# A change to a kernel

A Trainium2 kernel in raw Bass. Each change is traced through the code before it is run; then its result is given, and at the end why.

## The inputs

From the reference program:

~~~python
D_MODEL = 1024
BATCH = 1
SEQ = 512
DEPTH = 1
MIX_WIDTH = D_MODEL
GMLP_WIDTH = MIX_WIDTH // 2
RWKV_WIDTH = MIX_WIDTH - GMLP_WIDTH
HEAD_DIM = 64
GMLP_HEADS = GMLP_WIDTH // HEAD_DIM
RWKV_HEADS = RWKV_WIDTH // HEAD_DIM
CHUNK = 128
DECAY_LORA = 32
ICLR_LORA = 32
GATE_LORA = 96
RWKV_PROJ = 3 * RWKV_WIDTH + DECAY_LORA + ICLR_LORA + GATE_LORA
IN_WIDTH = 2 * GMLP_WIDTH + RWKV_PROJ
N_GROUPS = 4
EXPERTS_PER_GROUP = 8
N_EXPERTS = N_GROUPS * EXPERTS_PER_GROUP
TOP_K = 2
EXPERT_HIDDEN = 512
MOE_BLOCK = 128
RMS_EPS = 1e-6
LN_EPS = 1e-5
GN_EPS = 64e-5
DEPTH_2 = 2
PLE_DIM = 256
N_EVEN = (DEPTH_2 + 1) // 2
N_ODD = DEPTH_2 // 2
SSD_HEADS = 16
SSD_HEAD_DIM = 64
SSD_INNER = SSD_HEADS * SSD_HEAD_DIM
SSD_GROUPS = 2
SSD_HPG = SSD_HEADS // SSD_GROUPS
SSD_STATE = 128
SSD_CONV = 4
SSD_CHUNK = 128
SSD_XBC = SSD_INNER + 2 * SSD_GROUPS * SSD_STATE
SC_DIM = 1024
SC_CONV = 3
MIX_IN = SSD_INNER + SSD_XBC + SSD_HEADS + 3 * SC_DIM
MIX_OUT = SSD_INNER + SC_DIM
def setup_inputs(seed=0):
    out = dict(first_inputs(seed))
    for name, value in second_inputs(seed + 1).items():
        if name != "x":
            out[name + "_2"] = value
    return out
def setup_inputs(seed=0):
    import zlib
    import numpy as np
    out = dict(_drawn_inputs(seed))
    spreads = {}
    factors = {'ada_b': 4.974,
     'norm1_g': 3.462,
     'gmlp_ln_w': 7.621,
     'gmlp_ln_b': 29.05,
     'gmlp_bs': 3.46,
     'rwkv_w2': 6.962,
     'rwkv_a0': 2.727,
     'rwkv_k_k': 26.138,
     'rwkv_k_a': 5.449,
     'rwkv_gn_w': 27.071,
     'rwkv_gn_b': 46.335,
     'norm2_g': 3.524,
     'router_group_b': 8.0,
     'router_expert_b': 22.628,
     'ssd_conv_b_2': 8.0,
     'ssd_d_2': 4.399,
     'ssd_norm_w_2': 29.595,
     'b_qkv_2': 8.0,
     'attn_sinks_2': 8.0,
     'b_o_2': 5.052,
     'b_ple_gate_2': 8.0}
    for name, (base, spread) in spreads.items():
        noise = np.random.default_rng([zlib.crc32(name.encode()), seed]).standard_normal(out[name].shape)
        drawn = base * np.exp(spread * noise) if base else spread * noise
        out[name] = jnp.asarray(drawn.astype(out[name].dtype))
    for name, factor in factors.items():
        out[name] = (out[name] * factor).astype(out[name].dtype)
    return out
~~~

## The kernel

This version passes the check below. Parts that the changes do not touch are left out, as marked.

~~~python
from contextlib import ExitStack
import numpy as np
import concourse.bass as bass
from concourse import mybir
ALU = mybir.AluOpType
ACT = mybir.ActivationFunctionType
AX = mybir.AxisListType
F32 = mybir.dt.float32
I32 = mybir.dt.int32
F32R = mybir.dt.float32r
P = 128
SEQ = 512
D = 1024
KT = D // P
NCH = SEQ // P
HD = 64
LEVELS = 7
RAW = 4
RING = 8
UNIT = 2048
# ... lines 21 to 29 left out
FT = FF // P
# ... lines 31 to 109 left out
    def mat(group, key, layer, columns, k0=0, nk=KT):
# ... lines 111 to 114 left out
    def halves(name, lo):
        for j in range(2):
            mat((name, j), "w_in", 0, cols(lo + 256 * j, lo + 256 * j + 256))
# ... lines 118 to 167 left out
SPLIT_NO = {i: n for n, i in enumerate(SPLIT_UNITS)}
# ... lines 169 to 171 left out
GROUPS = [q for g in dict.fromkeys(p[0] for p in PLAN) if g[0] != "ada"
          for q in ([(*g, h) for h in range({"zv": 2, "ple_w": 4}[g[0]])] if g[0] in ("zv", "ple_w") else [g])]
GROUP_NO = {g: i for i, g in enumerate(GROUPS)}
# ... lines 175 to 197 stand in the diff
    a += [("da_t",), ("last",)]
# ... lines 199 to 212 left out
AUX = aux_plan()
AUX_NO = {name: i for i, name in enumerate(AUX)}
# ... lines 215 to 234 left out
        self.eng, self.sem, self.n = eng, sem, 0
# ... lines 236 to 241 left out
def build(nc, x_t, params, w_dense, p_t, w_moe, out_t, stop=None):
    ctx = ExitStack()
    with ctx:
# ... lines 245 to 249 left out
        sem = Named(nc, ctx)
# ... lines 251 to 255 left out
        mod = sb("mod", 48)
# ... lines 257 to 261 left out
        psA = ctx.enter_context(nc.psum_tensor("psA", [P, 4, 512], F32))
        ident, ones, blk = (masks[:, P * i:P * i + P] for i in range(3))
        strict_u = masks[:, 3 * P:4 * P]
        pair = masks[:, 3 * P:5 * P].rearrange("p (a t) -> p a t", a=2)
        level = [masks[:, (5 + i) * P:(6 + i) * P] for i in range(LEVELS)]
        FOUR = gain[:, 28:29]
        def pc(name, j=None, n=1):
            lo, w = PCOL[name]
            return par[:, lo:lo + w] if j is None else par[:, lo + j:lo + j + n]
        def flat(lo, n):
            return arena[:, lo:lo + n]
        def area(lo, tiles):
            return arena[:, lo:lo + tiles * SEQ].rearrange("p (k t) -> p k t", k=tiles)
        X, H, SQA, YC = area(0, 8), area(4096, 8), area(8192, 8), area(22528, 8)
        XF, SQAF = flat(0, 4096), flat(8192, 4096)
        o = 12288
        A, C, E, KK, R, K, V = (area(4096 + 2048 * i, 4) for i in range(7))
        AF, CF, EF, KKF, RF, KF, VF = (flat(4096 + 2048 * i, 2048) for i in range(7))
        LO = area(o + 14336, 3)
        sp = o + 14336 + 1536
# ... lines 282 to 288 stand in the diff
        HEADS = LO[:, 1, :]
        HEADS2 = flat(31744, 512)
# ... lines 291 to 293 left out
        AR = flat(10240, 4096).rearrange("p (a j c t) -> p j c a t", a=2, j=4, c=4)
        def ring_of(u, nk, nco):
            lo = (u % RAW) * UNIT
            return ring[:, lo:lo + nk * nco].rearrange("p (k n) -> p k n", k=nk)
        def bank(name):
            return psA[:, AUX_NO[name] % 4, :]
        def dbank(group):
            return psD[:, GROUP_NO[group] % 2, :, :]
        def ready(eng, name):
            eng.wait_ge(sem("aux_ready"), AUX_NO[name] + 1)
        def freed(name):
            return sem(f"aux_free{AUX_NO[name] % 4}")
        def group_ready(eng, group):
            eng.wait_ge(sem("units_done"), last_unit(("zv",) if group[0] == "zv" else group) + 1)
# ... lines 308 to 311 left out
        def parts_of(u, nk, nco):
            lo = 2 * (SPLIT_NO[u] % 2) * UNIT
# ... lines 314 to 322 left out
        class Ahead:
# ... lines 324 to 329 left out
            def enter(self, group):
                self(last_unit(("zv",) if group[0] == "zv" else group) + 1)
# ... lines 332 to 339 left out
        LORAS = [(("lora_wa",), 64, 0), (("lora_g",), 96, 2)]
# ... lines 341 to 353 stand in the diff
        pair_rows = nc.dram_tensor("pair_rows", (2 * SEQ, D), F32, kind="Internal").ap()
# ... lines 355 to 362 left out
        at = [0]
        def take_small(n, *shape):
            lo = at[0]
# ... lines 366 to 968 left out
        DT = [flat(21504 + 512 * i, 512) for i in range(8)]
        SELH = flat(21504, 2048).rearrange("p (h t) -> p h t", h=16)
        GB = [flat(25600 + 512 * i, 512) for i in range(4)]
# ... lines 972 to 991 left out
        SIG, PT_P = area(12288, 8), parts(24576, 25600, 2)
        PLE = area(16384, 8)
# ... lines 994 to 1002 left out
        ATS = flat(26880, 64 * 8)
# ... lines 1004 to 1562 left out
        def second_tensor(pe, aux, filled, dense, colsum, weights, product, tile_of, spread_stat):
# ... lines 1564 to 1686 left out
            for layer in range(2):
# ... lines 1688 to 1741 left out
                for half in range(2):
                    for j in GATE_TILES[half]:
                        dense(("gu", layer, j), xr, at=("gu", layer) if j == 0 else None)
                    for j in range(4):
                        dense(("down", layer, half, j),
                              lambda k: (HID_P[0][:, k % HS, :], HID_P[1][:, k % HS, :]),
                              at=("hid", layer) if j == 0 else None, order=lambda k, half=half: FT // 2 * half + k)
# ... lines 1749 to 1752 left out
        def finish(sp_):
            parts_ = 4 if stop is None else 1
            n = XF.shape[1] // parts_
            for i in range(parts_):
                sp_.wait_ge(sem("result"), i + 1)
                sp_.dma_start(out_t[:, n * i:n * i + n], XF[:, n * i:n * i + n]).then_inc(sem("stored"), 16)
            sp_.wait_ge(sem("stored"), 16 * parts_)
        @block.sync
        def _(sp_):
            sp_.dma_start(XF, x_t).then_inc(sem("x_in"), 16)
            sp_.dma_start(par[:, :], params).then_inc(sem("par_in"), 16)
            sp_.dma_start(WA2, w_dense[len(PLAN) + 1][:, 512:1024]).then_inc(sem("par_in"), 16)
            def load(i):
                _, nk, nco, _ = PLAN[i]
                if i >= RAW:
                    if i - RAW in SPLIT_NO:
                        sp_.wait_ge(sem("w_lo"), SPLIT_NO[i - RAW] + 1)
                    else:
                        sp_.wait_ge(sem("units_done"), i - RAW + 1)
                lo = (i % RAW) * UNIT
                sp_.dma_start(ring[:, lo:lo + nk * nco], w_dense[i, :, 0:nk * nco])\
                   .then_inc(sem(f"ring_full{i % RAW}"), 16)
# ... lines 1775 to 1781 stand in the diff
                        at = g1_at if n == 0 else g2_at
                        sp_.wait_ge(sem("units_done"), last_unit(("zu", h)) + 1)
                        sp_.dma_start(ring[:, at:at + UNIT], w_dense[len(PLAN) + n]).then_inc(sem(f"gm{n + 1}_in"), 16)
# ... lines 1785 to 1794 left out
        def _(pool):
# ... lines 1796 to 1825 left out
            def heads_map(dst):
                for c in range(NCH):
                    rows_ = slice(32 * c, 32 * c + 32)
                    step(pool.tensor_copy(dst[rows_].rearrange("p (h d) -> p h d", h=8),
# ... lines 1830 to 1842 stand in the diff
            if stop == 2:
# ... lines 1844 to 1846 left out
        def _(act):
# ... lines 1848 to 1853 left out
            def cut(n):
# ... lines 1855 to 1859 left out
                act.activation(parts_of(u, nk, nco)[0], ring_of(u, nk, nco), ACT.Copy).then_inc(sem("w_hi"), 1)
            ahead = Ahead(cut)
            ahead.limit = last_unit(("zu", 1))
            def x_hi(dst, src, **kw):
                act.activation(dst, src, ACT.Identity if kw else ACT.Copy, **kw).then_inc(sem("x_hi"), 1)
# ... lines 1865 to 1867 left out
            def mod_row(c, j, at, dst):
                n_ = ("mr", c, j)
                ready(act, n_)
                act.activation(dst[:, 256 * at:256 * at + 256], bank(n_)[:, 0:256], ACT.Copy)\
                   .then_inc(freed(n_), 1)
# ... lines 1873 to 1886 left out
            def halves(name, h, buf, first):
                ahead.enter((name, h))
                group_ready(act, (name, h))
                for b in range(2):
                    n = first + 2 * h + b
                    act.activation(buf[:, 2 * h + b, :], dbank((name, h))[:, b, :], ACT.Identity,
                                   scale=gain[:, 8 + n:9 + n]).then_inc(sem("shift_a"), 1)
                ahead.leave((name, h))
            def lora(g, w, i, n):
                ahead.enter(g)
                group_ready(act, g)
                act.activation(LO[0:w, i, :], dbank(g)[0:w, 0, :], ACT.Identity,
                               scale=gain[0:w, 8 + n:9 + n]).then_inc(sem("shift_a"), 1)
                ahead.leave(g)
            halves("k", 0, K, 4)
            halves("k", 1, K, 4)
            act.wait_ge(sem("kk_raw"), 1)
# ... lines 1904 to 1910 stand in the diff
                ready(act, ("wl", j))
                act.activation(C[:, j, :], bank(("wl", j)), ACT.Sigmoid, bias=pc("w0", j))\
                   .then_inc(freed(("wl", j)), 1)
            for j in range(4):
                ready(act, ("al", j))
# ... lines 1916 to 1924 stand in the diff
            act.activation(CF, CF, ACT.Exp, scale=DECAY).then_inc(sem("decay_exp"), 1)
# ... lines 1926 to 1934 stand in the diff
                act.activation(VTOK[:, 2 * h:2 * h + 2, :], dbank(("zv", h)), ACT.Gelu_apprx_tanh)\
                   .then_inc(group_freed(("zv", h)), 1)
            ahead.leave(("zv", 1))
            root(small[:, 48:52])
            group_ready(act, ("zu", 1))
            for h in range(2):
# ... lines 1941 to 1972 stand in the diff
            ahead(last_unit(("w_out", 0)))
# ... lines 1974 to 1983 left out
        def _(dve):
            step = Steps(dve, sem("dve_step"))
            asked = [0]
            def inv_sqrt(ins, ap):
                asked[0] += 1
                ins.then_inc(sem("root_in"), 1)
# ... lines 1990 to 1998 left out
            def take(name, ins):
                ins.then_inc(freed(name), 1)
                dve.wait_ge(freed(name), AUX_NO[name] // 4 + 1)
# ... lines 2002 to 2029 left out
            step(dve.tensor_tensor(mod[:, 0:16], MODC, pc("ada_b", 0, 16), ALU.add))
# ... lines 2031 to 2037 left out
            def halves(name, h, buf, first):
                ahead.enter((name, h))
                for b in range(2):
                    j, n = 2 * h + b, first + 2 * h + b
                    shifted[0] += 1
                    dve.wait_ge(sem("shift_a"), shifted[0])
                    dve.scalar_tensor_tensor(buf[:, j, 1:SEQ], dbank((name, h))[:, b, 0:SEQ - 1], pc("mu_r", n),
                                             buf[:, j, 1:SEQ], ALU.mult, ALU.add).then_inc(sem("shift_b"), 1)
                dve.wait_ge(sem("shift_b"), shifted[0])
                dve.nop().then_inc(group_freed((name, h)), 1)
                ahead.leave((name, h))
            def lora(g, w, i, n):
                ahead.enter(g)
                shifted[0] += 1
                dve.wait_ge(sem("shift_a"), shifted[0])
                dve.scalar_tensor_tensor(LO[0:w, i, 1:SEQ], dbank(g)[0:w, 0, 0:SEQ - 1],
                                         pc("mu_r", n)[0:w], LO[0:w, i, 1:SEQ], ALU.mult, ALU.add)\
                   .then_inc(sem("shift_b"), 1)
                dve.wait_ge(sem("shift_b"), shifted[0])
                dve.nop().then_inc(group_freed(g), 1)
                ahead.leave(g)
# ... lines 2059 to 2066 left out
            for j in range(4):
                ins = dve.tensor_scalar(KK[:, j, :], K[:, j, :], pc("k_k", j), None, ALU.mult)
# ... lines 2069 to 2075 left out
            for j in range(4):
                dve.wait_ge(freed(("al", j)), AUX_NO[("al", j)] // 4 + 1)
# ... lines 2078 to 2092 stand in the diff
            cum = EF.rearrange("p (g t) -> p g t", t=P)
            step(dve.tensor_scalar(half, cum[:, :, P - 1], 0.5, None, ALU.mult))
# ... lines 2095 to 2097 left out
            step(dve.tensor_copy(gv[:, :, 3:4], hv[:, :, 3:4]))
            step(dve.tensor_tensor(cum, cum, half.unsqueeze(2).to_broadcast([P, 16, P]), ALU.subtract))
# ... lines 2100 to 2115 stand in the diff
                   .then_inc(sem("ar"), 1)
# ... lines 2117 to 2127 stand in the diff
            for m in range(4):
                step(dve.bn_stats(st6[:, 6 * m:6 * m + 6], VTOK[:, m, :]))
# ... lines 2130 to 2133 left out
            for m in range(4):
                step(dve.scalar_tensor_tensor(VTOK[:, m, :], VTOK[:, m, :], agg[:, 2 * m:2 * m + 1], LN_W,
# ... lines 2136 to 2145 stand in the diff
                    dve.wait_ge(sem("gm2_in"), 16)
                    for h in range(2):
# ... lines 2148 to 2211 stand in the diff
                if c < NCH - 1:
                    n_ = ("st", c)
# ... lines 2214 to 2221 left out
                    take(n_, dve.tensor_tensor(t1v, psv, blkb, ALU.mult))
                    if c > 0:
# ... lines 2224 to 2235 stand in the diff
            by_chunk()
# ... lines 2237 to 2245 stand in the diff
                ready(dve, n_)
                take(n_, dve.tensor_tensor(YC[:, 4 + j, :], YC[:, 4 + j, :], bank(n_), ALU.mult))
# ... lines 2248 to 2269 left out
        def _(pe):
            done_aux = [0]
            def aux(name):
                n = done_aux[0]
                assert AUX[n] == name, (AUX[n], name)
                done_aux[0] += 1
                if n >= 4:
                    pe.wait_ge(sem(f"aux_free{n % 4}"), n // 4)
                return psA[:, n % 4, :]
            def filled(mm):
                mm.then_inc(sem("aux_ready"), 1)
# ... lines 2281 to 2336 left out
            def modulation(c, j, unit):
                out = aux(("mr", c, j))
                u, nk, nco = UNITS_OF[("ada", unit)][0]
                loaded(pe, u)
                w = ring_of(u, nk, nco)
                at = PCOL["c"][0]
                for k in range(KT):
                    mm = pe.matmul(out[32 * (k % 4):32 * (k % 4) + 32, 0:256], par[:, at + k:at + k + 32], w[:, k, :],
                                   start=(k < 4), stop=(k >= 4))
                mm.then_inc(sem("units_done"), 1)
                filled(pe.matmul(out[96:128, 256:257], par[:, at:at + 32], pc("c", 0), start=True, stop=True))
            def to_column(name, row, n, last):
                out = aux(name)
                pe.wait_ge(freed(last), AUX_NO[last] // 4 + 1)
                for i in range(n):
                    mm = pe.matmul(out[:, i:i + 1], row[:, P * i:P * i + P], FOUR, start=True, stop=True)
                filled(mm)
            pe.wait_ge(sem("consts"), 1)
# ... lines 2355 to 2372 left out
            def by_head(name, src, signal):
                out = aux(name)
                for j in range(4):
                    pe.wait_ge(sem(signal), j + 1 if signal == "gn_sq" else 1)
# ... lines 2377 to 2385 left out
            dense(("k", 1), hr)
# ... lines 2387 to 2393 stand in the diff
                filled(pe.matmul(aux(("al", j)), WA2[32:64, P * j:P * j + P], LO[32:64, 0, :], start=True, stop=True))
# ... lines 2395 to 2397 left out
            for j in range(4):
                pe.wait_ge(sem("rk"), j + 1)
# ... lines 2400 to 2405 stand in the diff
                    if i == 0:
                        pe.wait_ge(group_freed(("zv", b)), GROUP_NO[("zv", b)] // 2)
# ... lines 2408 to 2416 left out
            def mix_tokens(k):
                out = aux(("gm", k))
                pe.wait_ge(sem("ws_causal"), 1)
# ... lines 2420 to 2424 left out
            pe.wait_ge(sem("bk"), 8)
            for c in range(NCH):
# ... lines 2427 to 2432 left out
                pe.wait_ge(sem("ar"), 8)
                for nm, src in (("ab", A), ("ak", K)):
                    for q in range(4):
                        out = aux((nm, c, q))
                        hp = slice(HD * (q % 2), HD * (q % 2) + HD)
                        for i in range(2):
                            j = 2 * (q // 2) + i
                            mm = pe.matmul(out[:, 256 * i:256 * i + 256].rearrange("p (a t) -> p a t", a=2),
                                           src[hp, j, tk], AR[hp, j, c, :, :], start=True, stop=True)
# ... lines 2442 to 2479 stand in the diff
                for h in range(8):
# ... lines 2481 to 2483 left out
                                  start=True, stop=False, skip_group_check=True)
# ... lines 2485 to 2494 stand in the diff
                filled(mm)
# ... lines 2496 to 2498 left out
                pe.wait_ge(freed(("sa", c)), AUX_NO[("sa", c)] // 4 + 1)
                for h in range(8):
                    j, hp = h // 2, slice(HD * (h % 2), HD * (h % 2) + HD)
# ... lines 2502 to 2510 stand in the diff
                        ts_ = slice(P * j, P * j + P)
# ... lines 2512 to 2517 stand in the diff
                filled(pe.matmul(aux(("gnm", j)), blk, V[:, j, :], start=True, stop=True))
# ... lines 2519 to 2525 stand in the diff
            for h in range(4):
# ... lines 2527 to 2557 left out
~~~

## The check

Each version is built for the chip and then run in the instruction-level simulator with its race detector on. The run must end, and the outputs must be finite and agree with the reference within bounds. A version can fail by a data race, a semaphore race, a deadlock, NaN or inf, wrong values, a read of memory that it has not written, or a refusal by the build. The simulator fills memory that was never written with NaN and refuses most reads of bytes that still belong to an earlier tile.

## Change 1, to the kernel above

~~~diff
--- before.py
+++ after.py
@@ -175,23 +175,17 @@
 def aux_plan():
     a = [("mr", 0, 0), ("mr", 0, 1), ("ss", 1)] + [("mr", 0, j) for j in range(2, 8)] + [("kn",)]
     a += [("wl", j) for j in range(4)] + [("al", j) for j in range(4)]
-    a += [("ks", j) for j in range(4)] + [("bon", j) for j in range(4)]
+    a += [("ks", j) for j in range(4)] + [("bon", j) for j in range(4)] + [("lp", o) for o in range(2)]
     for c in range(NCH):
         a += [("bt", c), ("kt", c), ("vt", c)]
         a += [("ab", c, q) for q in range(4)] + [("ak", c, q) for q in range(4)]
-        for lv in range(LEVELS):
-            a += [("u", c, lv, q) for q in range(2)]
-            if 1 <= lv <= 4:
-                a += [("mr", c + 1, lv - 1)]
-            if lv > 0:
-                for q in range(2):
-                    if lv < LEVELS - 1:
-                        a += [("xn", c, lv, q)]
-                    a += [("xt", c, lv, q)]
-                if lv in (2, 4):
-                    a += [("mo", c, lv // 2 - 1)]
         g0, g1 = ([("gm", 2 * c)], [("gm", 2 * c + 1)]) if c < 2 else ([], [])
-        a += [("u0", c)] + g0 + [("sa", c)] + g1 + [("y", c)] + ([("st", c)] if c < NCH - 1 else [])
+        more = c < NCH - 1
+        a += [("u0", c)] + [("u", c, 5, q) for q in range(2)] + [("mr", c + 1, 0)]
+        a += [(n, c, 5, q) for q in range(2) for n in ("xn", "xt")] + [("mr", c + 1, 1)]
+        a += [("u", c, 6, q) for q in range(2)] + [("mo", c, 0), ("mr", c + 1, 2)]
+        a += [("xt", c, 6, q) for q in range(2)] + g0 + [("sa", c)] + g1 + [("y", c), ("mr", c + 1, 3)]
+        a += ([("st", c)] if more else []) + [("mo", c, 1)]
     a += [("gnm", j) for j in range(4)] + [("gnv",)] + [("gns", j) for j in range(4)] + [("gg", j) for j in range(4)]
     a += [("ss", 2), ("sb", 2), ("lg",), ("lt",)] + [("ht", m, h) for m in range(4) for h in range(2)] + [("rank",), ("idx",)]
     a += [("comb", k) for k in range(4)]
@@ -282,7 +276,7 @@
         BTK, KTK, VTK, UU, SAS = (flat(sp + 512 * i, 512) for i in range(5))
         ST, T2 = flat(sp + 2560, 512), flat(sp + 3072, 512)
         VTOK = area(sp + 2816, 4)
-        T1, RK_T = flat(sp, 512), area(sp, 4)
+        T1, RK_T = flat(sp, 512), area(sp + 2816, 4)
         WA2 = flat(sp + 2048, 512)
         NORM, NORM_C = flat(32512, P), flat(sp + 2560, 512)
         LN_W, LN_B = flat(sp, 512), flat(sp + 512, 512)
@@ -341,13 +335,21 @@
         VTMP = flat(sp, 2048)
         DECAY = -float(np.exp(-0.5))
         MODC = psD[:, 1, 1, 0:16]
-        LM = [CF[:, 0:1024], flat(o + 14336, 1024)]
+        LM = {5: CF[:, 0:1024], 6: flat(19456, 1024)}
         UI = CF[:, 1024:2048]
+        LOW, INV, STEP = CF[:, 0:1024], CF[:, 1024:2048], flat(sp + 2048, 256)
+        INV_T = flat(o + 14336, 1024)
         MROW0, MROW = flat(sp, 2048), small
         H_P = parts(o + 3 * 2048, o + 5 * 2048, 8)
         YC_P = parts(o, 4096, 8)
-        XI, XT = EF[:, 0:1024], EF[:, 1024:2048]
-        AB, AK = (flat(18432 + 2048 * i, 2048).rearrange("p (h a t) -> p h a t", h=8, a=2) for i in range(2))
+        XI, XT = flat(24576, 1024), flat(25600, 1024)
+        AB = flat(18432, 1024).rearrange("p (h t) -> p h t", h=8)
+        AK = flat(20480, 2048).rearrange("p (h a t) -> p h a t", h=8, a=2)
+        def diagonal(t, b):
+            return t[32 * b:32 * b + 32].rearrange("p (j o t) -> p o j t", j=4, o=2)[:, :, :, 32 * b:32 * b + 32]
+        def inverse_of(c, b):
+            return INV_T[32 * b:32 * b + 32].rearrange("p (o c j i) -> p o c j i", o=2, c=NCH, j=4)[:, :, c]
+        FILLED = [(XI, 32, 64, 0, 32), (XI, 96, P, 64, 96), (XT, 0, 32, 32, 64), (XT, 64, 96, 96, P), (XT, 0, 64, 64, P)]
         BLOCKS = N_EXP + MAX_OVER
         X0_P = parts(14336, 27648, 8)
         token_rows = nc.dram_tensor("token_rows", (SEQ, D), F32, kind="Internal").ap()
@@ -1775,7 +1777,7 @@
             for i in range(N_FIRST):
                 load(i)
                 if i == last_unit(("zu", 1)):
-                    sp_.wait_ge(sem("ar"), 4)
+                    sp_.wait_ge(sem("ar"), 8)
                     sp_.dma_start(flat(sp, 1024), w_dense[len(PLAN)][:, 1024:2048]).then_inc(sem("x_in"), 16)
                 if i == last_unit(("zu", 1)) + RAW:
                     for n, h in ((1, 0), (0, 1)):
@@ -1830,13 +1832,24 @@
                                           ident[rows_, 32 * c:32 * c + 8].unsqueeze(2).to_broadcast([32, 8, HD])))
             heads_map(HEADS)
             pool.nop().then_inc(sem("consts"), 1)
+            pool.wait_ge(sem("ar"), 4)
+            step(pool.memset(INV, 0.0))
+            pool.memset(INV[:, 0:1024:33], 1.0).then_inc(sem("consts"), 1)
+            group_ready(pool, ("zu", 1))
+            pool.memset(flat(24576, 2048), 0.0).then_inc(sem("consts"), 1)
             pool.wait_ge(sem("gm1_in"), 16)
             ws = G1[:, 0:1024].rearrange("p (h t) -> p h t", h=8)
             pool.affine_select(out=ws, in_=ws, compare_op=ALU.is_ge, fill=0.0, base=0,
                                pattern=[[0, 8], [1, P]], channel_multiplier=-1).then_inc(sem("ws_causal"), 1)
-            ready(pool, ("y", 1))
-            heads_map(HEADS2)
-            pool.nop().then_inc(sem("ws_causal"), 1)
+            for c in range(NCH - 1):
+                ready(pool, ("sa", c))
+                for t, p0, p1, t0, t1 in FILLED:
+                    step(pool.memset(t[p0:p1].rearrange("p (h t) -> p h t", h=8)[:, :, t0:t1], 0.0))
+                pool.nop().then_inc(sem("consts"), 1)
+                if c == 1:
+                    ready(pool, ("y", 1))
+                    heads_map(HEADS2)
+                    pool.nop().then_inc(sem("ws_causal"), 1)
             if stop == 1:
                 return
             moe_pool(pool, step)
@@ -1904,7 +1917,7 @@
             act.activation(EF, KKF, ACT.Square).then_inc(sem("kk_sq"), 1)
             lora(("lora_wa",), 64, 0, 12)
             act.wait_ge(sem("shift_b"), 5)
-            act.activation(LO[0:32, 0, :], LO[0:32, 0, :], ACT.Tanh).then_inc(sem("lora_w"), 1)
+            act.activation(LO[0:32, 0, :], LO[0:32, 0, :], ACT.Tanh).then_inc(sem("lora_act"), 1)
             halves("r", 0, R, 0)
             root(NORM)
             for j in range(4):
@@ -1916,9 +1929,6 @@
                 act.activation(A[:, j, :], bank(("al", j)), ACT.Sigmoid, bias=pc("a0", j))\
                    .then_inc(freed(("al", j)), 1)
             halves("r", 1, R, 0)
-            halves("v", 0, V, 8)
-            halves("v", 1, V, 8)
-            ready(act, ("bon", 3))
             act.wait_ge(sem("cum"), 1)
             act.activation(VTMP, EF, ACT.Exp, scale=DECAY).then_inc(sem("decay_exp"), 1)
             act.wait_ge(sem("cum"), 2)
@@ -1926,9 +1936,11 @@
             act.wait_ge(sem("decay_exp"), 1)
             act.activation(EF, EF, ACT.Exp, scale=-DECAY).then_inc(sem("decay_exp"), 1)
             act.activation(gain[:, 32:48], gain[:, 48:64], ACT.Exp, scale=DECAY).then_inc(sem("chunk_gain"), 1)
+            halves("v", 0, V, 8)
+            halves("v", 1, V, 8)
             lora(("lora_g",), 96, 2, 13)
             act.wait_ge(sem("shift_b"), 14)
-            act.activation(LO[0:96, 2, :], LO[0:96, 2, :], ACT.Sigmoid).then_inc(sem("lora_g"), 1)
+            act.activation(LO[0:96, 2, :], LO[0:96, 2, :], ACT.Sigmoid).then_inc(sem("lora_act"), 1)
             ahead.enter(("zv", 0))
             for h in range(2):
                 group_ready(act, ("zv", h))
@@ -1941,32 +1953,39 @@
                 act.activation(YC[:, 2 * h:2 * h + 2, :], dbank(("zu", h)), ACT.Gelu_apprx_tanh)\
                    .then_inc(group_freed(("zu", h)), 1)
             for c in range(NCH):
+                act.wait_ge(sem("consts"), c + 3)
+                act.wait_ge(sem("lm"), 1)
+                for b in range(4):
+                    ins = act.activation(diagonal(XT, b), inverse_of(c, b), ACT.Copy)
+                ins.then_inc(sem("xt_in"), 1)
                 for nm, buf in (("bt", BTK), ("kt", KTK), ("vt", VTK)):
                     ready(act, (nm, c))
                     if c > 0:
                         ready(act, ("st", c - 1))
                     act.activation(buf, bank((nm, c)), ACT.Copy).then_inc(freed((nm, c)), 1)
-                for lv in range(LEVELS):
+                ready(act, ("u0", c))
+                act.activation(UU, bank(("u0", c)), ACT.Copy).then_inc(freed(("u0", c)), 1)
+                for lv in (5, 6):
                     for q in range(2):
                         ready(act, ("u", c, lv, q))
                         act.activation(UI[:, 512 * q:512 * q + 512], bank(("u", c, lv, q)), ACT.Copy)\
                            .then_inc(freed(("u", c, lv, q)), 1)
-                    if 1 <= lv <= 4:
-                        n = lv - 1
-                        if lv == 3:
-                            ready(act, ("mo", c, 0))
-                        mod_row(c + 1, n, n % 2, MROW)
-                ready(act, ("u0", c))
-                act.activation(UU, bank(("u0", c)), ACT.Copy).then_inc(freed(("u0", c)), 1)
+                    if lv == 5:
+                        mod_row(c + 1, 0, 0, MROW)
+                        mod_row(c + 1, 1, 1, MROW)
+                    else:
+                        ready(act, ("mo", c, 0))
+                        mod_row(c + 1, 2, 0, MROW)
                 ready(act, ("sa", c))
                 act.activation(SAS, bank(("sa", c)), ACT.Copy).then_inc(freed(("sa", c)), 1)
                 ready(act, ("y", c))
                 act.activation(V[:, :, P * c:P * c + P],
                                bank(("y", c)).rearrange("p (j t) -> p j t", j=4), ACT.Copy)\
                    .then_inc(freed(("y", c)), 1)
+                mod_row(c + 1, 3, 1, MROW)
             for j in range(4):
                 act.wait_ge(sem("gn_c"), j + 1)
-                act.activation(C[:, j, :], E[:, j, :], ACT.Square).then_inc(sem("gn_sq"), 1)
+                act.activation(C[:, j, :], A[:, j, :], ACT.Square).then_inc(sem("gn_sq"), 1)
             root(NORM)
             act.wait_ge(sem("y_halves"), 2)
             ahead.limit = N_FIRST - 1
@@ -2078,15 +2097,6 @@
                 step(dve.tensor_scalar(T1, A[:, j, :], pc("k_a", j), gain[:, 24 + j:25 + j],
                                        ALU.mult, ALU.add))
                 step(dve.tensor_tensor(K[:, j, :], K[:, j, :], T1, ALU.mult))
-            halves("r", 1, R, 0)
-            for j in range(4):
-                dve.scalar_tensor_tensor(RK_T[:, j, :], R[:, j, :], pc("r_k", j), K[:, j, :],
-                                         ALU.mult, ALU.mult).then_inc(sem("rk"), 1)
-            for j in range(4):
-                ready(dve, ("ks", j))
-                take(("ks", j), dve.tensor_tensor(KK[:, j, :], KK[:, j, :], bank(("ks", j)), ALU.mult))
-                step(dve.tensor_tensor(A[:, j, :], A[:, j, :], KK[:, j, :], ALU.mult))
-            halves("v", 0, V, 8)
             for j in range(4):
                 step(dve.tensor_tensor_scan(E[:, j, :], reset[:, :], C[:, j, :], 0.0, ALU.mult, ALU.add))
             half = small[:, 64:80]
@@ -2100,16 +2110,20 @@
             dve.nop().then_inc(sem("cum"), 1)
             step(dve.tensor_tensor(CF, EF, CF, ALU.subtract))
             dve.nop().then_inc(sem("cum"), 1)
-            halves("v", 1, V, 8)
+            halves("r", 1, R, 0)
+            for j in range(4):
+                ready(dve, ("ks", j))
+                take(("ks", j), dve.tensor_tensor(KK[:, j, :], KK[:, j, :], bank(("ks", j)), ALU.mult))
+                step(dve.tensor_tensor(A[:, j, :], A[:, j, :], KK[:, j, :], ALU.mult))
+            for j in range(4):
+                dve.scalar_tensor_tensor(RK_T[:, j, :], R[:, j, :], pc("r_k", j), K[:, j, :],
+                                         ALU.mult, ALU.mult).then_inc(sem("rk"), 1)
+            halves("v", 0, V, 8)
             arr = [AR[:, j, :, 1, :] for j in range(4)]
             ara = [AR[:, j, :, 0, :] for j in range(4)]
             def cv(t, j):
                 return t[:, j, :].rearrange("p (c t) -> p c t", c=4)
             vt = VTMP.rearrange("p (k t) -> p k t", k=4)
-            dve.wait_ge(sem("decay_exp"), 1)
-            for j in range(4):
-                dve.tensor_tensor(arr[j], arr[j], cv(vt, j), ALU.mult).then_inc(sem("ar"), 1)
-            lora(("lora_g",), 96, 2, 13)
             dve.wait_ge(sem("decay_exp"), 2)
             for j in range(4):
                 dve.scalar_tensor_tensor(ara[j], ara[j], -1.0, cv(C, j), ALU.mult, ALU.mult)\
@@ -2117,11 +2131,40 @@
             dve.wait_ge(sem("decay_exp"), 3)
             for j in range(4):
                 dve.tensor_tensor(A[:, j, :], A[:, j, :], E[:, j, :], ALU.mult).then_inc(sem("bk"), 1)
+            dve.wait_ge(sem("rk"), 4)
+            for j in range(4):
                 dve.tensor_tensor(K[:, j, :], K[:, j, :], E[:, j, :], ALU.mult).then_inc(sem("bk"), 1)
+            for j in range(4):
+                dve.tensor_tensor(arr[j], arr[j], cv(vt, j), ALU.mult).then_inc(sem("ar"), 1)
             dve.wait_ge(sem("bk"), 8)
             dve.wait_ge(sem("ar"), 8)
+            halves("v", 1, V, 8)
+            for j in range(4):
+                ready(dve, ("bon", j))
+                take(("bon", j), dve.tensor_tensor(E[:, j, :], bank(("bon", j)), V[:, j, :], ALU.mult))
+            lora(("lora_g",), 96, 2, 13)
+            low = LOW.rearrange("p (i m) -> p i m", m=32)
+            inv = INV.rearrange("p (i j) -> p i j", j=32)
+            for o_ in range(2):
+                ready(dve, ("lp", o_))
+            at = AUX_NO[("lp", 0)] % 4
+            take(("lp", 0), dve.transpose(low, psA[:, at:at + 2, :].rearrange("p b (k i) -> p i (b k)", i=32)))
+            dve.nop().then_inc(freed(("lp", 1)), 1)
+            dve.wait_ge(sem("consts"), 2)
+            def substitute(m):
+                t = STEP[:, 0:(31 - m) * (m + 1)].rearrange("p (i j) -> p i j", j=m + 1)
+                shape = [P, 31 - m, m + 1]
+                step(dve.tensor_tensor(t, low[:, m + 1:, m].unsqueeze(2).to_broadcast(shape),
+                                       inv[:, m, 0:m + 1].unsqueeze(1).to_broadcast(shape), ALU.mult))
+                step(dve.tensor_tensor(inv[:, m + 1:, 0:m + 1], inv[:, m + 1:, 0:m + 1], t, ALU.add))
+            for m in range(14):
+                substitute(m)
+            ahead.enter(("zv", 0))
+            for m in range(14, 31):
+                substitute(m)
+            dve.transpose(INV_T.rearrange("p (k i) -> p i k", i=32), inv).then_inc(sem("lm"), 1)
+            dve.wait_ge(sem("lm"), 1)
             st6, agg = small[:, 0:24], small[:, 32:40]
-            ahead.enter(("zv", 0))
             for h in range(2):
                 dve.wait_ge(group_freed(("zv", h)), GROUP_NO[("zv", h)] // 2 + 1)
             ahead.leave(("zv", 1))
@@ -2136,10 +2179,6 @@
                                               ALU.subtract, ALU.mult))
                 dve.scalar_tensor_tensor(VTOK[:, m, :], VTOK[:, m, :], small[:, 48 + m:49 + m], LN_B,
                                          ALU.mult, ALU.add).then_inc(sem("v_norm"), 1)
-            group_ready(dve, ("zu", 1))
-            for j in range(4):
-                ready(dve, ("bon", j))
-                take(("bon", j), dve.tensor_tensor(YC[:, 4 + j, :], bank(("bon", j)), V[:, j, :], ALU.mult))
             def mixed(k):
                 n_ = ("gm", k)
                 if k == 0:
@@ -2148,64 +2187,55 @@
                         dve.wait_ge(group_freed(("zu", h)), GROUP_NO[("zu", h)] // 2 + 1)
                 ready(dve, n_)
                 bs = G2[:, 0, :].rearrange("p (j t) -> p j t", j=4)
-                t1 = MROW.rearrange("p (j t) -> p j t", j=4)
+                t1 = LM[5][:, 0:512].rearrange("p (j t) -> p j t", j=4)
                 take(n_, dve.tensor_tensor(t1, bank(n_).rearrange("p (j t) -> p j t", j=4), bs, ALU.add))
                 step(dve.tensor_tensor(YC[:, 0:4, P * k:P * k + P], YC[:, 0:4, P * k:P * k + P], t1, ALU.mult))
                 if k == 3:
                     dve.nop().then_inc(sem("y_halves"), 1)
+            lmv = {lv: t.rearrange("p (h t) -> p h t", h=8) for lv, t in LM.items()}
+            def columns(c, i):
+                n_ = ("mo", c, i)
+                ready(dve, n_)
+                lo = 16 + 8 * c + 4 * i
+                dve.tensor_tensor(mod[:, lo:lo + 4], bank(n_)[:, 0:4], pc("ada_b", lo, 4), ALU.add)\
+                   .then_inc(freed(n_), 1)
             for c in range(NCH):
+                dve.wait_ge(sem("consts"), c + 3)
+                for b in range(4):
+                    step(dve.transpose(diagonal(XI, b), inverse_of(c, b)))
                 for q in range(4):
-                    for nm, buf in (("ab", AB), ("ak", AK)):
-                        pass
-                for nm, buf in (("ab", AB), ("ak", AK)):
-                    for q in range(4):
-                        n_ = (nm, c, q)
+                    two = slice(4 * (q // 2) + q % 2, 4 * (q // 2) + q % 2 + 3, 2)
+                    n_ = ("ab", c, q)
+                    ready(dve, n_)
+                    if c > 0:
+                        ready(dve, ("y", c - 1))
+                    v = bank(n_).rearrange("p (h a t) -> p h a t", h=2, a=2)
+                    for lv in (5, 6):
+                        step(dve.tensor_tensor(lmv[lv][:, two], v[:, :, 0, :],
+                                               level[lv].unsqueeze(1).to_broadcast([P, 2, P]), ALU.mult))
+                    take(n_, dve.tensor_tensor(AB[:, two], v[:, :, 1, :],
+                                               pair[:, 1, :].unsqueeze(1).to_broadcast([P, 2, P]), ALU.mult))
+                dve.nop().then_inc(sem("lm"), 1)
+                for q in range(4):
+                    two = slice(4 * (q // 2) + q % 2, 4 * (q // 2) + q % 2 + 3, 2)
+                    n_ = ("ak", c, q)
+                    ready(dve, n_)
+                    take(n_, dve.tensor_tensor(AK[:, two], bank(n_).rearrange("p (h a t) -> p h a t", h=2, a=2),
+                                               pair.unsqueeze(1).to_broadcast([P, 2, 2, P]), ALU.mult))
+                for q in range(2):
+                    qs = slice(512 * q, 512 * q + 512)
+                    for nm, buf in (("xn", XI), ("xt", XT)):
+                        n_ = (nm, c, 5, q)
                         ready(dve, n_)
-                        if c > 0:
-                            ready(dve, ("y", c - 1))
-                        take(n_, dve.tensor_tensor(
-                            buf[:, 4 * (q // 2) + q % 2:4 * (q // 2) + q % 2 + 3:2], bank(n_).rearrange("p (h a t) -> p h a t", h=2, a=2),
-                            pair.unsqueeze(1).to_broadcast([P, 2, 2, P]), ALU.mult))
-                idb = ident.unsqueeze(1).to_broadcast([P, 8, P])
-                xiv, xtv = (t.rearrange("p (h t) -> p h t", h=8) for t in (XI, XT))
-                lmv = [t.rearrange("p (h t) -> p h t", h=8) for t in LM]
-                def level_part(lv):
-                    if lv >= 2:
-                        ready(dve, ("u", c, lv - 2, 1))
-                    dve.tensor_tensor(lmv[lv % 2], AB[:, :, 0, :], level[lv].unsqueeze(1).to_broadcast([P, 8, P]),
-                                      ALU.mult).then_inc(sem("lm"), 1)
-                level_part(0)
-                level_part(1)
-                for lv in range(LEVELS):
-                    if lv == 0:
-                        dve.wait_ge(sem("lm"), LEVELS * c + 1)
-                        step(dve.tensor_tensor(xtv, lmv[0], idb, ALU.add))
-                        for q in range(2):
-                            n_ = ("u", c, lv, q)
-                            ready(dve, n_)
-                            dve.wait_ge(freed(n_), AUX_NO[n_] // 4 + 1)
-                            qs = slice(4 * q, 4 * q + 4)
-                            dve.tensor_tensor(xiv[:, qs], UI.rearrange("p (h t) -> p h t", h=8)[:, qs],
-                                              idb[:, qs], ALU.add).then_inc(sem("x_new"), 1)
-                        continue
-                    if lv + 1 < LEVELS:
-                        level_part(lv + 1)
-                    for q in range(2):
-                        qs = slice(512 * q, 512 * q + 512)
-                        for nm, buf in (("xn", XI), ("xt", XT))[lv == LEVELS - 1:]:
-                            n_ = (nm, c, lv, q)
-                            ready(dve, n_)
-                            if nm == "xn" or lv == LEVELS - 1:
-                                dve.wait_ge(sem("x_new"), 2 * (LEVELS * c + lv - 1) + q + 1)
-                            dve.tensor_tensor(buf[:, qs], buf[:, qs], bank(n_), ALU.add).then_inc(freed(n_), 1)
-                        dve.wait_ge(freed(n_), AUX_NO[n_] // 4 + 1)
-                        dve.nop().then_inc(sem("x_new"), 1)
-                    if lv in (2, 4):
-                        n_ = ("mo", c, lv // 2 - 1)
-                        ready(dve, n_)
-                        lo = 16 + 8 * c + 4 * (lv // 2 - 1)
-                        dve.tensor_tensor(mod[:, lo:lo + 4], bank(n_)[:, 0:4], pc("ada_b", lo, 4), ALU.add)\
-                           .then_inc(freed(n_), 1)
+                        take(n_, dve.tensor_tensor(buf[:, qs], buf[:, qs], bank(n_), ALU.add))
+                    dve.nop().then_inc(sem("x_new"), 1)
+                columns(c, 0)
+                for q in range(2):
+                    qs = slice(512 * q, 512 * q + 512)
+                    n_ = ("xt", c, 6, q)
+                    ready(dve, n_)
+                    take(n_, dve.tensor_tensor(XT[:, qs], XT[:, qs], bank(n_), ALU.add))
+                    dve.nop().then_inc(sem("x_new"), 1)
                 if c < 2:
                     mixed(2 * c)
                     mixed(2 * c + 1)
@@ -2224,12 +2254,13 @@
                         step(dve.tensor_tensor(t1v, t1v, stv, ALU.add))
                     step(dve.tensor_tensor(stv, t1v, fac, ALU.mult))
                     dve.nop().then_inc(sem("state"), 1)
+                columns(c, 1)
             for c in range(NCH):
                 dve.wait_ge(freed(("y", c)), AUX_NO[("y", c)] // 4 + 1)
             for j in range(4):
                 n_ = ("gnm", j)
                 ready(dve, n_)
-                take(n_, dve.scalar_tensor_tensor(E[:, j, :], bank(n_), -1.0 / HD, V[:, j, :], ALU.mult, ALU.add))
+                take(n_, dve.scalar_tensor_tensor(A[:, j, :], bank(n_), -1.0 / HD, V[:, j, :], ALU.mult, ALU.add))
                 dve.nop().then_inc(sem("gn_c"), 1)
             ready(dve, ("gnv",))
             take(("gnv",), dve.tensor_scalar(NORM, bank(("gnv",))[:, 0:P], 1.0 / HD, 64e-5, ALU.mult, ALU.add))
@@ -2237,9 +2268,9 @@
             for j in range(4):
                 n_ = ("gns", j)
                 ready(dve, n_)
-                take(n_, dve.scalar_tensor_tensor(E[:, j, :], E[:, j, :], pc("gn_w", j), bank(n_),
+                take(n_, dve.scalar_tensor_tensor(A[:, j, :], A[:, j, :], pc("gn_w", j), bank(n_),
                                                   ALU.mult, ALU.mult))
-                step(dve.scalar_tensor_tensor(YC[:, 4 + j, :], E[:, j, :], pc("gn_b", j), YC[:, 4 + j, :],
+                step(dve.scalar_tensor_tensor(YC[:, 4 + j, :], A[:, j, :], pc("gn_b", j), E[:, j, :],
                                               ALU.add, ALU.add))
             for j in range(4):
                 n_ = ("gg", j)
@@ -2387,7 +2418,7 @@
             dense(("lora_wa",), hr, (64,))
             dense(("r", 0), hr)
             by_head(("kn",), E, "kk_sq")
-            pe.wait_ge(sem("lora_w"), 1)
+            pe.wait_ge(sem("lora_act"), 1)
             for j in range(4):
                 filled(pe.matmul(aux(("wl", j)), WA2[0:32, P * j:P * j + P], LO[0:32, 0, :], start=True, stop=True))
             for j in range(4):
@@ -2400,6 +2431,18 @@
                 filled(pe.matmul(aux(("bon", j)), blk, RK_T[:, j, :], start=True, stop=True))
             dense(("v", 1), hr)
             dense(("lora_g",), hr, (96,))
+            pe.wait_ge(sem("ar"), 4)
+            pe.wait_ge(sem("bk"), 4)
+            for o_ in range(2):
+                out = aux(("lp", o_))
+                hp = slice(HD * o_, HD * o_ + HD)
+                for c in range(NCH):
+                    for j in range(4):
+                        for b in range(4):
+                            rows_, at_ = slice(32 * b, 32 * b + 32), P * c + 32 * b
+                            mm = pe.matmul(out[rows_, 128 * c + 32 * j:128 * c + 32 * j + 32], A[hp, j, at_:at_ + 32],
+                                           AR[hp, j, c, 0, rows_], start=True, stop=True)
+                filled(mm)
             for i, (u, nk, nco) in enumerate(UNITS_OF[("zv",)]):
                 w = weights(u, nk, nco)
                 for b in range(2):
@@ -2442,38 +2485,8 @@
                         filled(mm)
                 def hs(t, h):
                     return t[:, P * h:P * h + P]
-                for lv in range(LEVELS):
-                    pe.wait_ge(sem("lm"), LEVELS * c + lv + 1)
-                    for q in range(2):
-                        out = aux(("u", c, lv, q))
-                        if lv > 0:
-                            pe.wait_ge(sem("x_new"), 2 * (LEVELS * c + lv - 1) + q + 1)
-                        for i in range(4):
-                            mm = pe.matmul(out[:, P * i:P * i + P], hs(LM[lv % 2], 4 * q + i),
-                                           ident if lv == 0 else hs(XI, 4 * q + i), start=True, stop=True)
-                        filled(mm)
-                    if 1 <= lv <= 4:
-                        modulation(c + 1, lv - 1, 7 + 4 * c + lv)
-                    if lv == 0:
-                        continue
-                    for q in range(2):
-                        n_ = ("u", c, lv, q)
-                        if lv < LEVELS - 1:
-                            out = aux(("xn", c, lv, q))
-                            pe.wait_ge(freed(n_), AUX_NO[n_] // 4 + 1)
-                            for i in range(4):
-                                mm = pe.matmul(out[:, P * i:P * i + P], hs(XT, 4 * q + i), hs(UI, 4 * q + i),
-                                               start=True, stop=True)
-                            filled(mm)
-                        out = aux(("xt", c, lv, q))
-                        pe.wait_ge(freed(n_), AUX_NO[n_] // 4 + 1)
-                        for i in range(4):
-                            mm = pe.matmul(out[:, P * i:P * i + P], hs(UI, 4 * q + i), hs(XT, 4 * q + i),
-                                           start=True, stop=True)
-                        filled(mm)
-                    if lv in (2, 4):
-                        to_column(("mo", c, lv // 2 - 1), MROW, 4, ("mr", c + 1, lv - 1))
-                pe.wait_ge(sem("x_new"), 2 * LEVELS * (c + 1))
+                pe.wait_ge(freed(("vt", c)), AUX_NO[("vt", c)] // 4 + 1)
+                pe.wait_ge(freed(("ak", c, 3)), AUX_NO[("ak", c, 3)] // 4 + 1)
                 if c > 0:
                     pe.wait_ge(sem("state"), c)
                 out = aux(("u0", c))
@@ -2485,10 +2498,43 @@
                     mm = pe.matmul(out[:, HD * h:HD * h + HD], AK[:, h, 0, :], VTK[:, HD * h:HD * h + HD],
                                    start=(c == 0), stop=(c == 0 or h % 2 == 1), skip_group_check=(c > 0))
                 filled(mm)
+                def part(lv, q):
+                    out = aux(("u", c, lv, q))
+                    if lv == 6:
+                        pe.wait_ge(sem("x_new"), 4 * c + q + 1)
+                    for i in range(4):
+                        mm = pe.matmul(out[:, P * i:P * i + P], hs(LM[lv], 4 * q + i), hs(XI, 4 * q + i),
+                                       start=True, stop=True)
+                    filled(mm)
+                def new(nm, lv, q):
+                    n_ = ("u", c, lv, q)
+                    out = aux((nm, c, lv, q))
+                    pe.wait_ge(freed(n_), AUX_NO[n_] // 4 + 1)
+                    one, two = (XT, UI) if nm == "xn" else (UI, XT)
+                    for i in range(4):
+                        mm = pe.matmul(out[:, P * i:P * i + P], hs(one, 4 * q + i), hs(two, 4 * q + i),
+                                       start=True, stop=True)
+                    filled(mm)
+                pe.wait_ge(sem("lm"), c + 2)
+                for q in range(2):
+                    part(5, q)
+                modulation(c + 1, 0, 8 + 4 * c)
+                pe.wait_ge(sem("xt_in"), c + 1)
+                for q in range(2):
+                    new("xn", 5, q)
+                    new("xt", 5, q)
+                modulation(c + 1, 1, 9 + 4 * c)
+                for q in range(2):
+                    part(6, q)
+                to_column(("mo", c, 0), MROW, 4, ("mr", c + 1, 1))
+                modulation(c + 1, 2, 10 + 4 * c)
+                for q in range(2):
+                    new("xt", 6, q)
                 if c < 2:
                     mix_tokens(2 * c)
                 out = aux(("sa", c))
                 pe.wait_ge(freed(("u0", c)), AUX_NO[("u0", c)] // 4 + 1)
+                pe.wait_ge(sem("x_new"), 4 * c + 4)
                 for h in range(8):
                     mm = pe.matmul(out[:, HD * h:HD * h + HD], hs(XT, h), UU[:, HD * h:HD * h + HD],
                                    start=True, stop=True)
@@ -2502,9 +2548,10 @@
                     o_ = out[hp, P * j:P * j + P]
                     if c > 0:
                         pe.matmul(o_, ST[:, HD * h:HD * h + HD], AR[:, j, c, 1, :], start=True, stop=False)
-                    pe.matmul(o_, SAS[:, HD * h:HD * h + HD], AB[:, h, 1, :], start=(c == 0), stop=False)
+                    pe.matmul(o_, SAS[:, HD * h:HD * h + HD], AB[:, h, :], start=(c == 0), stop=False)
                     mm = pe.matmul(o_, VTK[:, HD * h:HD * h + HD], AK[:, h, 1, :], start=False, stop=True)
                 filled(mm)
+                modulation(c + 1, 3, 11 + 4 * c)
                 if c < NCH - 1:
                     out = aux(("st", c))
                     for j in range(4):
@@ -2512,6 +2559,7 @@
                         pe.matmul(out[:, ts_], BTK[:, ts_], SAS[:, ts_], start=True, stop=False)
                         mm = pe.matmul(out[:, ts_], KTK[:, ts_], VTK[:, ts_], start=False, stop=True)
                     filled(mm)
+                to_column(("mo", c, 1), MROW, 4, ("mr", c + 1, 3))
             for c in range(NCH):
                 pe.wait_ge(freed(("y", c)), AUX_NO[("y", c)] // 4 + 1)
             for j in range(4):
@@ -2519,7 +2567,7 @@
             by_head(("gnv",), C, "gn_sq")
             pe.wait_ge(sem("ws_causal"), 2)
             to_heads("gns", HEADS2, 2)
-            pe.wait_ge(sem("lora_g"), 1)
+            pe.wait_ge(sem("lora_act"), 2)
             for j in range(4):
                 mm = pe.matmul(aux(("gg", j)), g2[0:96, 3, P * j:P * j + P], LO[0:96, 2, :], start=True, stop=True)
                 filled(mm)
~~~

### Trace

1. The hunks in order.
 - `aux_plan`: adds `("lp", 0..1)`, drops levels 0 to 4, reorders each chunk's names over the four `psA` banks.
 - Buffers: `RK_T` moves to sp+2816. `LOW`, `INV`, `STEP`, `INV_T` are new. `XI`, `XT` move to 24576 and 25600, `AB` shrinks, and `LM` becomes {5, 6}.
 - Sync: the LN table load waits `ar` 8 instead of 4.
 - Pool: `INV` set to identity, `XI`/`XT` zeroed, refills per chunk, all counted on `consts`.
 - Activation: `lora_act`, V halves later, `xt_in`, only levels 5 and 6, `UU` earlier.
 - Vector: scan before `r` 1, `ara` before `arr`, bonus into `E` and taken early, substitution, new chunk loop, group norm in `A`.
 - Tensor: `lp` products, reordered chunk loop, `lora_act` 2.

2. Arena, in fp32 words: A 4096, C 6144, E 8192, KK 10240, R 12288, K 14336, V 16384 (to 18432). AB is 18432–19456, LM[6] 19456–20480, AK 20480–22528, YC 22528–26624. LO starts at 26624 and sp = 28160. `XI` and `XT` cover YC tiles 4 to 7, so the bonus must leave YC; it goes to `E[:, j, :]`, whose last earlier readers are the `bk` multiplies, and `dve.wait_ge(sem("bk"), 8)` precedes it. Closed.

3. Does the moved `RK_T` (30976–33024) hit `NORM` (32512)? `NORM` feeds the `ks` products. The `rk` writes now follow `ready(dve, ("ks", j))` for all four j. `VTMP` (28160–30208) no longer shares bytes with `RK_T`. Closed by that reordering.

4. Is `E` overwritten by the scan before the `kn` products read it? Activation runs `root(NORM)` before the `al` sigmoids, and the root needs the `kn` sums. The vector engine waits `freed(("al", j))` before the scan. Activation completes in order, so `kn` is over.

5. `lp` numbering: mr/ss/mr are 0–8, kn 9, wl 10–13, al 14–17, ks 18–21, bon 22–25, lp 26 and 27. Banks are 2 and 3, so `psA[:, at:at + 2, :]` with at = 2 is contiguous and in range. `lp` 0 needs `aux_free2` ≥ 6, the last being `bon` 0, taken before the vector engine reaches `lp`. Each bank sees one K row range (`hp` for one `o_`), so no two row tiles share a bank. All are single start/stop products, so the Trainium skill's rule that a first matmul clears written bits over a bank and quadrant harms no sum.

6. Substitution. The transpose puts head (o, c, j) on partition 32b+k, with `low[i, m]` = row i, column m. Step m updates rows m+1..31 with the finished row m, which solves X = I + LX. The largest `STEP` is (31−15)·16 = 256 words, which fits. `INV[:, 0:1024:33]` gives 32 diagonal elements. `consts` 2 precedes; `ar` ≥ 4 means the four `ara` readers of C are done, since the vector engine issues them first. Closed.

7. `INV_T` (26624–27648) covers LO 0, LO 1 and `HEADS`; their `wl`, `al` and `ks` products are complete by then. `inverse_of` orders (o, c, j, i), and `diagonal` gives (o, j, t) for h = 2j+o. The shapes agree at [32, 2, 4, 32].

8. Refills: `consts` goes 3, then 4, 5, 6 after `sa` 0, 1, 2; the readers wait c+3, that is 3, 4, 5, 6. Level 5 fills XI at rows 32:64 columns 0:32 and rows 96:128 columns 64:96, and level 6 fills only XT at 0:64, 64:128. `FILLED` names these and the XT mirrors. Closed.

9. Counts: `lm` is 1 after `INV_T`, then c+2. `x_new` is 4 per chunk; `part(6, q)` waits 4c+q+1 and `sa` waits 4c+4. `shift_b` stays 5 and 14. The tensor order u0, u5, u5, mr, xn, xt, xn, xt, mr, u6, u6, mo, mr, xt, xt matches `AUX`. `MROW` half 0 is rewritten for `mr` 2 only after `ready(act, ("mo", c, 0))`. No cycle is seen.

10. The bytes at sp: `LN_W` = 28160–28672 and `LN_B` = 28672–29184. `BTK` and `KTK` are the same words. The vector engine reads `LN_W` and `LN_B` in the four `v_norm` pairs; activation writes `BTK` for c = 0 by `act.activation(buf, bank((nm, c)), ACT.Copy)`. What orders that write after those reads?

11. Before the change: `bt` 0 was aux 26, bank 2, so `aux(("bt", 0))` waited for `bon` 0 (22) to be freed. The vector engine took `bon` only after the `v_norm` loop. So `ready(act, ("bt", 0))` implied that `LN_W` and `LN_B` had been read, with `kt` 0 likewise behind `bon` 1.

12. After the change: `bt` 0 is 28, bank 0, and waits for `bon` 2 (24). `kt` 0 is 29, bank 1, and waits for `bon` 3. Both are now taken right after `halves("v", 1, V, 8)`, before the substitution and well before `bn_stats`. `vt` 0 is 30 and waits only for `lp` 0.

13. Other paths for activation at c = 0: `consts` 3 comes from pool after `group_ready(pool, ("zu", 1))`; `lm` 1 comes before `st6` is touched; `root(small[:, 48:52])` feeds the first normalising multiply, so it precedes it. `group_ready(act, ("zu", 1))` depends on the tensor engine and on weight cuts, which `ahead.leave(("zv", 1))` places before the statistics. None follows `v_norm`.

14. Could the left-out tensor lines wait `v_norm`? The bodies around `bt`/`kt`/`vt` and the `zu` products are left out. The printed waits there are `bk` 8 and, after them, `ar` 8. `v_norm` naturally serves `mix_tokens`, which runs only after u0 and levels 5 and 6; a wait placed there would be too late for `BTK`. An unseen wait is possible but nothing printed shows one.

15. Timing does not help either. After the root, the vector engine still has eight long operations, each followed by a wait for the next. Activation has two Gelus and four small diagonal copies before writing `BTK`, then `KTK`. The Trainium skill says engines run independently and are ordered only by semaphores.

16. Are `small`'s scalars at 48:52 also exposed to `mod_row`? `modulation(c + 1, 0, …)` follows `pe.wait_ge(sem("lm"), c + 2)`, which the vector engine raises after `v_norm`. Closed, in contrast to step 13.

17. Weighing: the new inverse, the refills and the counts hold. Moving the bonus take removed the bank dependency that kept activation's `BTK`/`KTK` copies behind the LN reads. An unordered write against read in sp..sp+1024 is met at chunk 0. The forecast is a data race; left-out waits are the main doubt.

Verdict before the run: it fails with a data race (chance of passing: 14 in 100).

### Result

The version passed the check.

## Why change 1 passed

A near version failed with a data race:

~~~text
RaceCondition: Serialization hazard (Pool instruction with Q7 core 0 writing SBUF partitions 32-47 then Pool instruction with Q7 core 2 writing SBUF partitions 32-47): the earlier instruction is Pool instruction #56 and engine Pool is only synchronized with Pool instructions through #55 when the current instruction issues; two Q7 cores both reading, or both writing, the same 16 SBUF partitions at the same time can corrupt data and hang the Pool engine (seen on trn2 hardware). Make the Pool engine wait for the earlier instruction's completion before it issues the current one.
Earlier instruction:
[cut]
~~~

From that version to this one:

~~~diff
--- before.py
+++ after.py
@@ -1845,6 +1845,6 @@
                 ready(pool, ("sa", c))
                 for t, p0, p1, t0, t1 in FILLED:
-                    ins = pool.memset(t[p0:p1].rearrange("p (h t) -> p h t", h=8)[:, :, t0:t1], 0.0)
-                ins.then_inc(sem("consts"), 1)
+                    step(pool.memset(t[p0:p1].rearrange("p (h t) -> p h t", h=8)[:, :, t0:t1], 0.0))
+                pool.nop().then_inc(sem("consts"), 1)
                 if c == 1:
                     ready(pool, ("y", 1))
~~~

The place most likely to break is the Pool refill after each `sa`. The rule comes from the message: two Q7 cores must not both read, or both write, the same 16 partitions at once. In a Pool instruction the cores are counted from the operand's start partition.

`FILLED` mixes starts. `(XI, 32, 64, 0, 32)` gives core 0 partitions 32-47; `(XT, 0, 64, 64, P)` gives those partitions to core 2. The bytes differ (XI and XT), but the partitions are the same. The near version issued all five memsets and incremented only on the last. Its message names core 0, then core 2, on 32-47; those two entries are the only two in the list with that order and those cores on 32-47.

`step(pool.memset(t[p0:p1]...` puts the Pool engine's own wait between memsets, and `pool.nop().then_inc(sem("consts"), 1)` follows the last.

The first refill is also covered. `pe.wait_ge(sem("ws_causal"), 1)` in `mix_tokens(0)` comes before `sa` 0, so `ready(pool, ("sa", c))` implies that `affine_select` is done. It implies too that `XT` has been read, and `XI` with it, because `part(6, q)` is earlier on the tensor engine.

The `BTK` and `LN_W` overlap raised no report; the printed lines do not show which wait orders it.

The trace in hindsight. Step 8 closed the refills with "`FILLED` names these and the XT mirrors". It checked regions and `consts` values, but never which Q7 core writes which partitions or why each memset is wrapped in `step`. Setting the starts 32, 96, 0, 64 and 0 beside each other would have shown core 0 and core 2 meeting on 32-47, and `step` as the guard.

Steps 10 to 15 took the forecast from an order not found in the printed lines. The bank arithmetic in steps 11 and 12 recounts correctly: `bt` 0 is 28 and waits for `bon` 2. It proves only that one old ordering path went away, not that none remains. The race detector reported no race there, so step 17's race is refuted for this run. Step 15's count of operations could not decide order either way, and its "each followed by a wait for the next" holds only for the `LN_W` operations: the `LN_B` ones are not wrapped in `step` and only increment `v_norm`. The fault named there is absent from the passing version as far as the detector sees; the chip was not run.

To carry over. When a change adds Pool instructions on partition slices with different starts, work out each one's cores from its own start partition and look for a completion wait between any two whose different cores share 16 partitions, even when their bytes differ.
